# A change to a kernel

A Trainium2 kernel in raw Bass. Each change is traced through the code before it is run; then its result is given, and at the end why.

## The inputs

From the reference program:

~~~python
D_MODEL = 1024
BATCH = 1
SEQ = 512
DEPTH = 2
D_MIX = D_MODEL
CA = D_MIX // 2
A_GROUPS = 8
CONV_WIDTH = 31
CB = D_MIX // 2
GB = 4
DB = CB // GB
CHUNK = 128
N_HEADS = 16
HEAD_DIM = D_MIX // N_HEADS
Q_BLOCK = 128
D_FF = 2816
N_EVEN = (DEPTH + 1) // 2
N_ODD = DEPTH // 2
EPS = 1e-6
kernel_name = "hybrid_conv_gmlp_stickbreaking_macaron"
_drawn_inputs = setup_inputs
def setup_inputs(seed: int = 0) -> dict:
    key = jax.random.key(seed)
    ks = iter(jax.random.split(key, 32))
    f32 = jnp.float32
    def nrm(shape, fan_in):
        return jax.random.normal(next(ks), shape, f32) * (fan_in ** -0.5)
    def gain(shape):
        return 1.0 + 0.02 * jax.random.normal(next(ks), shape, f32)
    def bias(shape, s=0.02):
        return s * jax.random.normal(next(ks), shape, f32)
    return {
        "x": jax.random.normal(next(ks), (BATCH, SEQ, D_MODEL), f32),
        "g_ffn1": gain((DEPTH, D_MODEL)),
        "w_ffn1_gate": nrm((DEPTH, D_MODEL, D_FF), D_MODEL),
        "w_ffn1_up": nrm((DEPTH, D_MODEL, D_FF), D_MODEL),
        "w_ffn1_down": nrm((DEPTH, D_FF, D_MODEL), D_FF),
        "g_mix": gain((DEPTH, D_MODEL)),
        "w_in_ab": nrm((N_EVEN, D_MODEL, 2 * CA + 2 * CB), D_MODEL),
        "conv_w": nrm((N_EVEN, CONV_WIDTH, CA), CONV_WIDTH),
        "conv_b": bias((N_EVEN, CA)),
        "ln_a_g": gain((N_EVEN, CA)),
        "ln_a_b": bias((N_EVEN, CA)),
        "ln_v_g": gain((N_EVEN, GB, DB)),
        "ln_v_b": bias((N_EVEN, GB, DB)),
        "sp_w": nrm((N_EVEN, GB, CHUNK, CHUNK), CHUNK),
        "sp_b": 1.0 + bias((N_EVEN, GB, CHUNK), 0.1),
        "w_out_ab": nrm((N_EVEN, CA + CB, D_MODEL), CA + CB),
        "w_qkv": nrm((N_ODD, D_MODEL, 3 * D_MIX), D_MODEL),
        "w_o": nrm((N_ODD, D_MIX, D_MODEL), D_MIX),
        "g_ffn2": gain((DEPTH, D_MODEL)),
        "w_ffn2_gate": nrm((DEPTH, D_MODEL, D_FF), D_MODEL),
        "w_ffn2_up": nrm((DEPTH, D_MODEL, D_FF), D_MODEL),
        "w_ffn2_down": nrm((DEPTH, D_FF, D_MODEL), D_FF),
        "g_final": gain((D_MODEL,)),
    }
def setup_inputs(seed=0):
    import zlib
    import numpy as np
    out = dict(_drawn_inputs(seed))
    spreads = {}
    factors = {'g_ffn1': 4.817,
     'g_mix': 2.753,
     'conv_b': 3.974,
     'ln_a_g': 7.214,
     'ln_a_b': 7.502,
     'ln_v_g': 7.275,
     'ln_v_b': 7.749,
     'g_ffn2': 6.987,
     'g_final': 2.824}
    for name, (base, spread) in spreads.items():
        noise = np.random.default_rng([zlib.crc32(name.encode()), seed]).standard_normal(out[name].shape)
        drawn = base * np.exp(spread * noise) if base else spread * noise
        out[name] = __import__('jax').numpy.asarray(drawn.astype(out[name].dtype))
    for name, factor in factors.items():
        out[name] = (out[name] * factor).astype(out[name].dtype)
    return out
~~~

## The kernel

This version passes the check below. Parts that the changes do not touch are left out, as marked.

~~~python
from contextlib import ExitStack
import concourse.bass as bass
from concourse import mybir
F32 = mybir.dt.float32
F32R = mybir.dt.float32r
ALU = mybir.AluOpType
ACT = mybir.ActivationFunctionType
AX = mybir.AxisListType
P = 128
S = 512
D = 1024
DT = D // P
TT = S // P
# ... lines 14 to 16 left out
CA = 512
CT = CA // P
TAPS = 31
PAD = TAPS - 1
GB = 4
# ... lines 22 to 31 left out
C_ATT = 3 * FFN_CHUNKS + CONV_CHUNKS
CHUNKS = 4 * FFN_CHUNKS + CONV_CHUNKS + ATT_CHUNKS
NORM_FFN = [0, 2, 3, 5]
NORM_CONV, NORM_ATT, NORM_FINAL = 1, 4, 6
# ... lines 36 to 42 stand in the diff
EXP_LN_SET = 6
def trunk_kernel(nc, x, g_ffn1, w_ffn1_gate, w_ffn1_up, w_ffn1_down, g_mix, w_in_ab, conv_w, conv_b,
                 ln_a_g, ln_a_b, ln_v_g, ln_v_b, sp_w, sp_b, w_out_ab, w_qkv, w_o, g_ffn2,
                 w_ffn2_gate, w_ffn2_up, w_ffn2_down, g_final, out):
    ctx = ExitStack()
    with ctx:
        def sb(name, shape, dt=F32, scope=ctx):
            return scope.enter_context(nc.sbuf_tensor(name, shape, dt))
        def sem(name):
            return ctx.enter_context(nc.semaphore(name))
        x_res = sb("x_res", [P, DT, S])
        xg_hi = sb("xg_hi", [P, DT, S], F32R)
        xg_lo = sb("xg_lo", [P, DT, S], F32R)
# ... lines 56 to 58 left out
        sq = sb("sq", [P, S])
        ssq = sb("ssq", [P, S])
        rms = sb("rms", [P, S])
        rinv = sb("rinv", [P, S])
        tok_rms = sb("tok_rms", [P, TT])
        tok_rinv = sb("tok_rinv", [P, TT])
        ones = sb("ones", [P, P])
# ... lines 66 to 68 left out
        params = sb("params", [P, PARAM_ROWS])
        taps = sb("taps", [P, TAPS * CT])
        eps_col = sb("eps_col", [P, 1])
        ps = ctx.enter_context(nc.psum_tensor("ps", [P, 8, 512], F32))
        with ExitStack() as begin:
            x_tok = sb("x_tok", [P, TT, D], scope=begin)
            param_rows = sb("param_rows", [PARAM_ROWS, P], scope=begin)
            conv_rows = sb("conv_rows", [TAPS * CT, P], scope=begin)
        with ExitStack() as ffn_scope:
            hid_hi = sb("hid_hi", [P, FT, S], F32R, ffn_scope)
            hid_lo = sb("hid_lo", [P, FT, S], F32R, ffn_scope)
            gate = sb("gate", [P, 2, S], scope=ffn_scope)
            up = sb("up", [P, 2, S], scope=ffn_scope)
# ... lines 82 to 97 stand in the diff
            sp_lo = sb("sp_lo", [P, GB, P], F32R, conv_scope)
# ... lines 99 to 104 stand in the diff
            qk_f = sb("qk_f", [P, S], scope=att_scope)
            qk_hi = sb("qk_hi", [P, 2, 2, S], F32R, att_scope)
            qk_lo = sb("qk_lo", [P, 2, 2, S], F32R, att_scope)
            keep = sb("keep", [P, SCORES], scope=att_scope)
            keep_hi = sb("keep_hi", [P, SCORES], F32R, att_scope)
            keep_lo = sb("keep_lo", [P, SCORES], F32R, att_scope)
            prob = sb("prob", [P, SCORES], scope=att_scope)
            prob_hi = sb("prob_hi", [P, SCORES], F32R, att_scope)
            prob_lo = sb("prob_lo", [P, SCORES], F32R, att_scope)
            o_att = sb("o_att", [P, DT, S], scope=att_scope)
        with ExitStack() as end:
            out_tok = sb("out_tok", [P, TT, D], scope=end)
# ... lines 117 to 125 left out
        w_used = sem("w_used")
        x_ready = sem("x_ready")
        xg_hi_made = sem("xg_hi_made")
        xg_lo_made = sem("xg_lo_made")
        x_added = sem("x_added")
# ... lines 131 to 145 left out
        pool_step = sem("pool_step")
        dve_step = sem("dve_step")
        act_step = sem("act_step")
# ... lines 149 to 154 stand in the diff
        v_std_made = sem("v_std_made")
        v_rstd_made = sem("v_rstd_made")
        v_normed = sem("v_normed")
# ... lines 158 to 160 left out
        u_scaled = sem("u_scaled")
# ... lines 162 to 165 left out
        conv_made = sem("conv_made")
        ysum_made = sem("ysum_made")
        y_mean_sum = sem("y_mean_sum")
        y_centred = sem("y_centred")
        y_squared = sem("y_squared")
        ysq_sum_made = sem("ysq_sum_made")
        y_var_sum = sem("y_var_sum")
        y_std_made = sem("y_std_made")
        y_normed = sem("y_normed")
# ... lines 175 to 180 stand in the diff
        proj_summed = sem("proj_summed")
        proj_scaled = sem("proj_scaled")
        proj_hi_made = sem("proj_hi_made")
# ... lines 184 to 214 left out
        def three(pe, to, a_hi, a_lo, b_hi, b_lo, start, stop=False):
            pe.matmul(to, a_hi, b_hi, start=start, stop=False, skip_group_check=True)
            pe.matmul(to, a_hi, b_lo, start=False, stop=False, skip_group_check=True)
            return pe.matmul(to, a_lo, b_hi, start=False, stop=stop, skip_group_check=True)
# ... lines 219 to 290 left out
        def _(pe):
            def sum_squares():
                return pe.matmul(ps[:, 6, :], ones[:, :], ssq[:, :], start=True, stop=True)
            def sum_squares_tok():
                for t in range(TT):
                    mm = pe.matmul(ps[:, 7, t:t + 1], ssq[:, t * P:(t + 1) * P], ones[:, 0:1], start=True, stop=True)
                return mm
            def tile(slot, n):
                return w_hi[:, slot, n * P:(n + 1) * P], w_lo[:, slot, n * P:(n + 1) * P]
            def pair_chunk(slot, banks, norm=None, tok=False, wait_x=None):
                for k in range(DT):
                    if wait_x is not None:
                        pe.wait_ge(xg_lo_made, wait_x * DT + k + 1)
                    for n in range(2):
                        mm = three(pe, ps[:, banks[n], :], *tile(slot, n * DT + k),
# ... lines 306 to 312 left out
            def ffn(n):
# ... lines 314 to 322 left out
                with pe.Fori(0, DT // 2) as i:
                    for q in range(2):
                        pe.wait_ge(x_ready, 2 * i + ((norm + 1) * DT + q - 1))
                        for s in range(2):
                            pe.wait_ge(w_lo_made, 4 * i + (c0 + FT + 2 * q + s + 1))
                            for k in range(HK):
# ... lines 329 to 333 left out
                                mm = three(pe, ps[:, 4 + q, :], *tile(s, k), hid_hi[:, h, :], hid_lo[:, h, :],
                                           start=(h == 0), stop=(h == FT - 1))
                            mm.then_inc(w_used, 1)
            def v_chunk(slot, k0, bank0, stop, wait_x=None):
                for k in range(4):
# ... lines 339 to 341 left out
                    for t in range(TT):
                        mm = three(pe, ps[:, bank0 + t, :], xg_hi[:, k0 + k, t * P:(t + 1) * P],
                                   xg_lo[:, k0 + k, t * P:(t + 1) * P], w_h, w_l,
                                   start=(k0 + k == 0), stop=(k0 + k == DT - 1))
                return mm
# ... lines 347 to 349 left out
            pe.transpose(ps[:, 7, P:P + TAPS * CT], conv_rows[:, :], ident[0:TAPS * CT, 0:TAPS * CT]).then_inc(turned, 1)
            for j in range(DT):
                if j == DT - 1:
                    pe.wait_ge(turned_out, 1)
                for t in range(TT):
                    if j == 0:
                        pe.wait_ge(x_loaded[t], 16)
                    mm = pe.transpose(ps[:, j, t * P:(t + 1) * P], x_tok[:, t, j * P:(j + 1) * P], ident[:, :])
                mm.then_inc(turned, 1)
            pe.wait_ge(x_ready, DT)
            ffn(0)
            c0 = C_CONV
            for i in range(CT):
# ... lines 363 to 367 left out
                pair_chunk(s, (2 * s, 2 * s + 1), NORM_CONV if first else None, first, NORM_CONV if first else None)
            pe.wait_ge(mixer_params, 16 * 4)
            pe.wait_ge(a_val_scaled, 3)
# ... lines 371 to 382 stand in the diff
                pair_chunk(i, (2 * i, 2 * i + 1))
            pe.wait_ge(sp_ready, 1)
            pe.wait_ge(v_centred, TT)
            for g in range(GB):
                for t in range(TT):
                    pe.wait_ge(v_n_lo_made, t + 1)
                    mm = three(pe, ps[:, 4 + g, t * P:(t + 1) * P], v_n_hi[:, t, g * P:(g + 1) * P],
                               v_n_lo[:, t, g * P:(g + 1) * P], sp_hi[:, g, :], sp_lo[:, g, :], start=True, stop=True)
                mm.then_inc(mixed, 1)
# ... lines 392 to 419 stand in the diff
            for n in range(4):
                half, kh = n // 2, n % 2
                pe.wait_ge(w_lo_made, c0 + n + 1)
# ... lines 423 to 425 left out
                mm = v_chunk(n % 2, 4 * kh, 4 * half, kh == 1, NORM_ATT if half == 0 else None)
                mm.then_inc(w_used, 1)
# ... lines 428 to 431 left out
            def project(n):
# ... lines 433 to 438 left out
                for k in range(DT):
                    mm = three(pe, ps[:, 6, :], *tile(slot, (n % 2) * DT + k), xg_hi[:, k, :], xg_lo[:, k, :],
                               start=(k == 0), stop=(k == DT - 1))
                mm.then_inc(w_used if n % 2 else proj_summed, 1)
# ... lines 443 to 445 left out
            def scores(h):
# ... lines 447 to 450 left out
                for b in range(TT):
                    r = slice(r0, r0 + DH)
                    mm = three(pe, zcols(h, b), qk_hi[r, j % 2, 1, b * P:(b + 1) * P],
                               qk_lo[r, j % 2, 1, b * P:(b + 1) * P], qk_hi[r, j % 2, 0, b * P:S],
                               qk_lo[r, j % 2, 0, b * P:S], start=(b < 3))
                mm.then_inc(scores_summed, 1)
            def suffix(h):
                pe.wait_ge(keep_lo_made, h + 1)
                for b in range(TT):
                    for part in (keep_hi, keep_lo):
                        off = KEY_OFF[b]
                        mm = pe.matmul(zcols(h, b), neg_tri[:, :], part[:, off:off + KEY_COLS[b]],
                                       start=False, stop=False, skip_group_check=True)
                        for later in range(b + 1, TT):
                            off = KEY_OFF[later]
                            mm = pe.matmul(zcols(h, b, later - b), neg_ones[:, :],
                                           part[:, off:off + KEY_COLS[later]],
                                           start=False, stop=False, skip_group_check=True)
                mm.then_inc(suffix_summed, 1)
            def attend(h):
# ... lines 471 to 474 left out
                for b in range(TT):
                    off = KEY_OFF[b]
                    cols = slice(off, off + KEY_COLS[b])
                    mm = three(pe, ps[:, 7, b * P:S], v_hi[:, b, j * P:(j + 1) * P], v_lo[:, b, j * P:(j + 1) * P],
                               prob_hi[:, cols], prob_lo[:, cols], start=(b == 0), stop=(b == TT - 1))
                mm.then_inc(att_summed, 1)
            def out_tile(q, bank):
                n, k0 = q // 4, 4 * (q // 8)
                pe.wait_ge(w_lo_made, c0 + 13 + n)
                for k in range(4):
                    pe.wait_ge(o_lo_made, k0 + k + 1)
                    cols = slice((k0 + k) * P, (k0 + k + 1) * P)
                    mm = three(pe, ps[:, bank, :].rearrange("p (t c) -> p t c", t=TT), *tile(n % 2, 4 * k + q % 4),
                               v_hi[:, :, cols], v_lo[:, :, cols], start=(k == 0), stop=(k == 3))
                if q % 4 == 3:
                    mm.then_inc(w_used, 1)
                else:
# ... lines 492 to 498 stand in the diff
            for n in range(3):
                project(n)
            for h in range(HEADS + 2):
# ... lines 502 to 510 left out
                    project(h + 3)
                if h >= 13 and h < 17:
                    out_part(2 * (h - 13) + 1)
            for j in range(DT):
# ... lines 515 to 521 stand in the diff
            sum_squares_tok().then_inc(tok_summed, 1)
            order = [0, 1, 2, 3, 4, 5, 6, 0]
            for t in range(TT):
                for half in range(2):
                    n = 2 * t + half
                    for m in range(4):
# ... lines 528 to 530 left out
                        mm = pe.transpose(ps[:, order[n], m * P:(m + 1) * P],
                                          x_res[:, 4 * half + m, t * P:(t + 1) * P], ident[:, :])
                    mm.then_inc(fin_turned, 1)
        @block.scalar
        def _(act):
            steps = [0]
            def step(ins):
                steps[0] += 1
                ins.then_inc(act_step, 1)
                act.wait_ge(act_step, steps[0])
            def split_hi(c, slot, loads, cols=SLOT):
                act.wait_ge(w_loaded[slot], loads)
                act.wait_ge(w_used, c - 1)
                act.activation(w_hi[:, slot, 0:cols], stage[:, slot, 0:cols], ACT.Copy).then_inc(w_hi_made, 1)
            def split_static(c, cols=SLOT):
                if c < CHUNKS:
                    act.wait_ge(w_loaded[c % 2], 32 * (c // 2 + 1))
                    if c >= 2:
                        act.wait_ge(w_used, c - 1)
                    act.activation(w_hi[:, c % 2, 0:cols], stage[:, c % 2, 0:cols], ACT.Copy).then_inc(w_hi_made, 1)
            def x_tile(n, j, ready):
                act.wait_ge(x_ready, ready)
                act.activation(xg_hi[:, bass.ds(j, 1), :].rearrange("p a s -> p (a s)"),
                               x_res[:, bass.ds(j, 1), :].rearrange("p a s -> p (a s)"), ACT.Copy,
                               scale=params[:, bass.ds(j + GAIN_ROW[n], 1)]).then_inc(xg_hi_made, 1)
            def token_rms(n):
                act.wait_ge(ssq_summed, n + 1)
                act.activation(rms[:, :], ps[:, 6, :], ACT.Sqrt, bias=eps_col[:, 0:1], scale=1.0 / D).then_inc(rms_made, 1)
            def token_rms_tok(n):
                act.wait_ge(tok_summed, n)
                act.activation(tok_rms[:, :], ps[:, 7, 0:TT], ACT.Sqrt, bias=eps_col[:, 0:1],
                               scale=1.0 / D).then_inc(tok_rms_made, 1)
# ... lines 563 to 599 left out
            def final_tile(j, ready):
                act.wait_ge(ssq_added, ready)
                act.activation(x_res[:, bass.ds(j, 1), :].rearrange("p a s -> p (a s)"),
                               x_res[:, bass.ds(j, 1), :].rearrange("p a s -> p (a s)"), ACT.Copy,
                               scale=params[:, bass.ds(j + GAIN_ROW[NORM_FINAL], 1)]).then_inc(y_fin_made, 1)
# ... lines 605 to 617 left out
            for i in range(CT):
                split_static(c0 + i + 1)
                if i == 0:
                    token_rms(NORM_CONV)
# ... lines 622 to 629 stand in the diff
            split_static(c0 + 7)
            act.wait_ge(v_stat_made, 1)
            act.activation(v_stat[:, :, :], v_stat[:, :, :], ACT.Sqrt, bias=eps_col[:, 0:1], scale=1.0 / P).then_inc(v_std_made, 1)
            split_static(c0 + 8)
            for t in range(TT):
                act.wait_ge(v_normed, t + 1)
                act.activation(v_n_hi[:, t, :], v_cen[:, t].rearrange("p g c -> p (g c)"), ACT.Copy).then_inc(v_n_hi_made, 1)
            for g in range(GB):
                act.wait_ge(b_made, g + 1)
                act.activation(ab_hi[:, CT + g, :], u[:, g, :], ACT.Copy).then_inc(b_hi_made, 1)
            split_static(c0 + 9)
            split_static(c0 + 10)
            split_static(c0 + 11)
            for i in range(CT):
# ... lines 644 to 650 stand in the diff
                               bias=params[:, ROW_LN_B + i:ROW_LN_B + i + 1]).then_inc(a_silu, 1)
                act.wait_ge(a_silu, i + 1)
                act.activation(ab_hi[:, i, :], y[:, i, :], ACT.Copy).then_inc(a_hi_made, 1)
            for j in range(4):
                x_tile(2, j, 2 * DT + j + 1)
            split_static(c0 + 12)
            for j in range(4, DT):
                x_tile(2, j, 2 * DT + j + 1)
            ffn(1)
            ffn(2)
            c0 = C_ATT
            for n in range(4):
# ... lines 663 to 666 left out
                if n % 2:
                    half = n // 2
                    act.wait_ge(tok_rinv_made, 2)
                    act.wait_ge(w_used, c0 + n + 1)
                    for t in range(TT):
                        act.activation(v_hi[:, t, half * 512:(half + 1) * 512], ps[:, 4 * half + t, :], ACT.Copy,
                                       scale=tok_rinv[:, t:t + 1]).then_inc(v_hi_made, 1)
            def split_proj(n):
                act.wait_ge(proj_scaled, n + 1)
                act.activation(qk_hi[:, (n // 2) % 2, n % 2, :], qk_f[:, :], ACT.Copy).then_inc(proj_hi_made, 1)
# ... lines 677 to 679 left out
            def split_out(j):
                act.wait_ge(o_copied, 2 * j + 2)
                act.activation(v_hi[:, :, j * P:(j + 1) * P], o_att[:, j, :].rearrange("p (t c) -> p t c", t=TT),
                               ACT.Copy).then_inc(o_hi_made, 1)
# ... lines 684 to 689 left out
            for h in range(HEADS + 2):
                if h < HEADS:
# ... lines 692 to 694 left out
                    step(act.activation(keep[:, :], zall(h), ACT.Abs))
                    step(act.activation(keep[:, :], keep[:, :], ACT.Exp, scale=-1.0))
                    act.activation(keep[:, :], keep[:, :], ACT.Ln, bias=1.0).then_inc(log1p_made, 1)
# ... lines 698 to 720 left out
            for n in range(1, 8, 2):
# ... lines 722 to 725 left out
                act.activation(out_tok[:, t, half * 512:(half + 1) * 512], ps[:, [0, 1, 2, 3, 4, 5, 6, 0][n], :], ACT.Copy,
                               scale=tok_rinv[:, t:t + 1]).then_inc(fin_scaled, 1)
        @block.vector
        def _(dve):
            steps = [0]
            def step(ins):
                steps[0] += 1
                ins.then_inc(dve_step, 1)
                dve.wait_ge(dve_step, steps[0])
                return ins
# ... lines 736 to 739 left out
            def split_static(c, cols=SLOT):
                if c < CHUNKS:
                    split_lo(c, c % 2, cols)
# ... lines 743 to 749 left out
            def add_to_x(j, bank, factor, done):
                xj = x_res[:, bass.ds(j, 1), :].rearrange("p a s -> p (a s)")
                dve.scalar_tensor_tensor(xj, ps[:, bank, :], factor, xj, ALU.mult, ALU.add).then_inc(done, 1)
# ... lines 753 to 760 left out
            def hidden(c_used, count, prev, s):
# ... lines 762 to 764 left out
                dve.tensor_tensor(gate[:, s, :], ps[:, 2 * s, :], rinv[:, :], ALU.mult).then_inc(gate_scaled, 1)
                dve.tensor_tensor(up[:, s, :], ps[:, 2 * s + 1, :], rinv[:, :], ALU.mult).then_inc(up_scaled, 1)
                dve.wait_ge(silu_made, count)
                dve.wait_ge(up_scaled, count)
                dve.tensor_tensor(up[:, s, :], gate[:, s, :], up[:, s, :], ALU.mult).then_inc(gated, 1)
            def ffn(n):
# ... lines 771 to 786 left out
                def down(j, q, next_cols):
# ... lines 788 to 790 left out
                    dve.wait_ge(w_used, 2 * j + (c0 + FT + 2))
                    add_to_x(j, 4 + q, 0.5, x_ready)
# ... lines 793 to 800 left out
            dve.tensor_copy(params[:, :], ps[:, 7, 0:PARAM_ROWS])
            dve.tensor_copy(taps[:, :], ps[:, 7, P:P + TAPS * CT]).then_inc(turned_out, 1)
            dve.wait_ge(turned_out, 1)
            for j in range(DT):
                dve.wait_ge(turned, j + 2)
                dve.tensor_copy(x_res[:, j, :], ps[:, j, :]).then_inc(x_ready, 1)
                if j:
                    x_low(0, j - 1, j)
            x_low(0, DT - 1, DT)
# ... lines 810 to 816 stand in the diff
                    i = min((i for i in tiles if taken[i] < TAPS), key=lambda i: taken[i])
                    k = taken[i]
                    seen, yi = a_pad[:, i, k:k + S], y[:, i, :]
                    w = taps[:, k * CT + i:k * CT + i + 1]
                    if k:
                        dve.wait_ge(dve_step, last[i])
                        ins = dve.scalar_tensor_tensor(yi, seen, w, yi, ALU.mult, ALU.add)
                    else:
                        ins = dve.tensor_scalar(yi, seen, w, params[:, ROW_CONV_B + i:ROW_CONV_B + i + 1],
                                                ALU.mult, ALU.add)
                    taken[i] += 1
                    if taken[i] == TAPS:
                        ins.then_inc(conv_made, 1)
                    else:
                        steps[0] += 1
                        last[i] = steps[0]
                        ins.then_inc(dve_step, 1)
            def gate_pair(i):
                dve.wait_ge(w_used, c0 + i + 1)
                dve.tensor_tensor(g_buf[:, 0, :], ps[:, 2 * (i % 2) + 1, :], rinv[:, :], ALU.mult).then_inc(a_gate_scaled, 1)
                dve.tensor_tensor(g_buf[:, 1, :], ps[:, 2 * (i % 2), :], rinv[:, :], ALU.mult).then_inc(a_val_scaled, 1)
                dve.wait_ge(a_val_scaled, i + 1)
                dve.wait_ge(a_sigmoid, i + 1)
                step(dve.tensor_tensor(a_pad[:, i, PAD:PAD + S], g_buf[:, 0, :], g_buf[:, 1, :], ALU.mult))
            def scale_u(g):
                dve.tensor_tensor(u[:, g, :], ps[:, g, :], rinv[:, :], ALU.mult).then_inc(u_scaled, 1)
            split_static(c0 + 1)
            step(dve.memset(a_pad[:, :, 0:PAD], 0.0))
            invert_rms(NORM_CONV)
            invert_rms_tok(1)
            step(dve.tensor_tensor(rinv2[:, :], tok_rinv[:, :], tok_rinv[:, :], ALU.mult))
            gate_pair(0)
            split_static(c0 + 2)
# ... lines 850 to 865 stand in the diff
                step(dve.tensor_reduce(v_mean[:, t, :], raw, AX.X, ALU.add))
                dve.scalar_tensor_tensor(v_cen[:, t], v_mean[:, t, :].unsqueeze(2).to_broadcast([P, GB, P]), -1.0 / P,
                                         raw, ALU.mult, ALU.add).then_inc(v_centred, 1)
            split_static(c0 + 7)
            for t in range(TT):
                dve.wait_ge(v_squared, t + 1)
                ins = dve.tensor_reduce(v_stat[:, t, :], u[:, t, :].rearrange("p (g c) -> p g c", g=GB), AX.X, ALU.add)
# ... lines 873 to 898 stand in the diff
                                       ps[:, 4 + g, :].rearrange("p (t c) -> p t c", t=TT),
# ... lines 900 to 922 stand in the diff
                dve.wait_ge(y_squared, CT)
                dve.tensor_tensor(y[:, i, :], y[:, i, :], g_buf[:, 1, :], ALU.mult).then_inc(y_normed, 1)
# ... lines 925 to 936 stand in the diff
            c0 = C_ATT
            for n in range(4):
                split_static(c0 + n + 1)
# ... lines 940 to 942 left out
                if n % 2:
                    half = n // 2
                    for t in range(TT):
                        dve.wait_ge(v_hi_made, 4 * half + t + 1)
                        cols = slice(half * 512, (half + 1) * 512)
                        dve.scalar_tensor_tensor(v_lo[:, t, cols], ps[:, 4 * half + t, :], tok_rinv[:, t:t + 1],
                                                 v_hi[:, t, cols].bitcast(F32), ALU.mult,
                                                 ALU.subtract).then_inc(v_lo_made, 1)
            def scale_proj(n):
                if n % 2:
                    dve.wait_ge(w_used, c0 + 5 + n // 2)
                else:
                    dve.wait_ge(proj_summed, n // 2 + 1)
                dve.scalar_tensor_tensor(qk_f[:, :], ps[:, 6, :], 1.0 if n % 2 else DH ** -0.5, rinv[:, :],
                                         ALU.mult, ALU.mult).then_inc(proj_scaled, 1)
            def proj_low(n):
                dve.wait_ge(proj_scaled, n + 1)
                dve.wait_ge(proj_hi_made, n + 1)
                dve.tensor_tensor(qk_lo[:, (n // 2) % 2, n % 2, :], qk_f[:, :],
                                  qk_hi[:, (n // 2) % 2, n % 2, :].bitcast(F32), ALU.subtract).then_inc(proj_lo_made, 1)
# ... lines 963 to 966 left out
            def split_out(j):
                dve.wait_ge(o_hi_made, j + 1)
                cols = slice(j * P, (j + 1) * P)
                dve.tensor_tensor(v_lo[:, :, cols], o_att[:, j, :].rearrange("p (t c) -> p t c", t=TT),
                                  v_hi[:, :, cols].bitcast(F32), ALU.subtract).then_inc(o_lo_made, 1)
            def add_part(q):
                if q % 4 == 3:
                    dve.wait_ge(w_used, c0 + 13 + q // 4)
# ... lines 975 to 981 left out
            for h in range(HEADS + 2):
# ... lines 983 to 988 left out
                elif h == 16:
                    split_static(c0 + 14)
                if h < HEADS:
                    dve.wait_ge(log1p_made, h + 1)
                    dve.scalar_tensor_tensor(keep[:, :], zall(h), 0.0, keep[:, :], ALU.max, ALU.add).then_inc(keep_made, 1)
# ... lines 994 to 997 left out
                if h < HEADS:
# ... lines 999 to 1003 left out
                    dve.tensor_tensor(keep_lo[:, :], keep[:, :], keep_hi[:, :].bitcast(F32),
                                      ALU.subtract).then_inc(keep_lo_made, 1)
                if 1 <= h <= HEADS:
# ... lines 1007 to 1011 left out
                    dve.tensor_tensor(prob_lo[:, :], prob[:, :], prob_hi[:, :].bitcast(F32),
                                      ALU.subtract).then_inc(prob_lo_made, 1)
                if h >= 3 and h % 2:
                    split_out((h - 3) // 2)
            for j in range(DT):
# ... lines 1017 to 1023 stand in the diff
                    dve.wait_ge(o_half_summed, j + 1 - j // 4)
                add_to_x(j, 4 + j % 4, 1.0, x_ready)
                x_low(5, j, 5 * DT + j + 1)
            ffn(3)
            invert_rms_tok(3)
            for n in range(0, 8, 2):
# ... lines 1030 to 1033 left out
                dve.tensor_scalar(out_tok[:, t, half * 512:(half + 1) * 512], ps[:, [0, 1, 2, 3, 4, 5, 6, 0][n], :],
                                  tok_rinv[:, t:t + 1], None, ALU.mult).then_inc(fin_scaled, 1)
        @block.gpsimd
        def _(pool):
            steps = [0]
            def step(ins):
                steps[0] += 1
                ins.then_inc(pool_step, 1)
                pool.wait_ge(pool_step, steps[0])
# ... lines 1043 to 1049 left out
            def square_tile(j, count):
                pool.wait_ge(x_ready, count)
                xj = x_res[:, bass.ds(j, 1), :].rearrange("p a s -> p (a s)")
                pool.tensor_tensor(sq[:, :], xj, xj, ALU.mult).then_inc(sq_made, 1)
                pool.wait_ge(sq_made, count)
                pool.tensor_tensor(ssq[:, :], ssq[:, :], sq[:, :], ALU.add).then_inc(ssq_added, 1)
                pool.wait_ge(ssq_added, count)
            def ffn(n):
                f0, norm = n * FT, NORM_FFN[n]
                with pool.Fori(0, FT // 2) as i:
                    for s in range(2):
                        pool.wait_ge(hid_hi_made, 2 * i + (f0 + s + 1))
                        pool.tensor_tensor(hid_lo[:, bass.ds(2 * i + s, 1), :].rearrange("p a s -> p (a s)"),
                                           up[:, s, :], hid_hi[:, bass.ds(2 * i + s, 1), :].rearrange(
                                               "p a s -> p (a s)").bitcast(F32), ALU.subtract).then_inc(hid_lo_made, 1)
# ... lines 1065 to 1067 left out
            def mask_diagonals(of, compare, count_sem):
                for b in range(TT):
                    at = KEY_OFF[b]
                    ins = pool.affine_select(out=of[:, at:at + P], in_=of[:, at:at + P], compare_op=compare, fill=0.0,
                                             base=0, pattern=[[1, P]], channel_multiplier=-1)
                ins.then_inc(count_sem, 1)
            step(pool.memset(ident[:, :], 0.0))
            pool.affine_select(out=ident[:, :], in_=ident[:, :], compare_op=ALU.not_equal, fill=1.0, base=0,
                               pattern=[[-1, P]], channel_multiplier=1).then_inc(consts_made, 1)
            pool.memset(ones[:, :], 1.0)
            pool.memset(eps_col[:, :], EPS)
            step(pool.memset(neg_ones[:, :].bitcast(F32), -1.0))
            pool.affine_select(out=neg_tri[:, :], in_=neg_ones[:, :].bitcast(F32), compare_op=ALU.is_ge, fill=0.0, base=0,
                               pattern=[[-1, P]], channel_multiplier=1).then_inc(consts_made, 1)
            clear_ssq(0)
# ... lines 1083 to 1088 stand in the diff
                                         pattern=[[1, P]], channel_multiplier=-1)
            step(ins)
            step(pool.tensor_copy(sp_hi[:, :, :], sp_rows[:, :, :]))
            pool.tensor_tensor(sp_lo[:, :, :], sp_rows[:, :, :], sp_hi[:, :, :].bitcast(F32), ALU.subtract).then_inc(sp_ready, 1)
            for t in range(TT):
# ... lines 1094 to 1096 left out
                v4 = v_cen[:, t]
                step(pool.tensor_tensor(v4, v4, v_rstd[:, t, :].unsqueeze(2).to_broadcast([P, GB, P]), ALU.mult))
                vt = v4.rearrange("p g c -> p (g c)")
                step(pool.tensor_tensor(vt, vt, lnv_g[:, :], ALU.mult))
                pool.tensor_tensor(vt, vt, lnv_b[:, :], ALU.add).then_inc(v_normed, 1)
            for g in range(GB):
                pool.wait_ge(b_hi_made, g + 1)
                pool.tensor_tensor(ab_lo[:, CT + g, :], u[:, g, :], ab_hi[:, CT + g, :].bitcast(F32),
# ... lines 1105 to 1114 stand in the diff
            pool.wait_ge(y_squared, 3)
            step(pool.tensor_tensor(sq[:, :], sq[:, :], ysq[2], ALU.add))
            pool.wait_ge(y_squared, 4)
            pool.tensor_tensor(sq[:, :], sq[:, :], ysq[3], ALU.add).then_inc(ysq_sum_made, 1)
# ... lines 1119 to 1137 left out
_OUT = ((1, S, D), "float32")
# ... lines 1139 to 1154 left out
~~~

## The check

Each version is built for the chip and then run in the instruction-level simulator with its race detector on. The run must end, and the outputs must be finite and agree with the reference within bounds. A version can fail by a data race, a semaphore race, a deadlock, NaN or inf, wrong values, a read of memory that it has not written, or a refusal by the build. The simulator fills memory that was never written with NaN and refuses most reads of bytes that still belong to an earlier tile.

## Change 1, to the kernel above

~~~diff
--- before.py
+++ after.py
@@ -36,7 +36,10 @@
 GAIN_ROW = [0, 2 * DT, 4 * DT, DT, 3 * DT, 5 * DT, 6 * DT]
 ROW_LN_G, ROW_LN_B, ROW_CONV_B = 7 * DT, 7 * DT + CT, 7 * DT + 2 * CT
 PARAM_ROWS = 7 * DT + 3 * CT
-TAPS_AT = [10, 10, 10, 12, 6, 6, 6, 6, 10]
+PE_TILE = CT - 1
+PE_TAPS = 31
+DVE_TAPS = TAPS * CT - PE_TAPS
+TAPS_AT = [10, 10, 8, 3, 2, 20, 20, 2, 4]
 KEY_COLS = [S - P * b for b in range(TT)]
 KEY_OFF = [0, 512, 1024, 896]
 SCORES = 1280
@@ -82,16 +85,10 @@
         with ExitStack() as conv_scope:
             a_pad = sb("a_pad", [P, CT, PAD + S], scope=conv_scope)
             y = sb("y", [P, CT, S], scope=conv_scope)
-            u = sb("u", [P, GB, S], scope=conv_scope)
-            v_cen = sb("v_cen", [P, TT, GB, P], scope=conv_scope)
-            v_n_hi = sb("v_n_hi", [P, TT, S], F32R, conv_scope)
-            v_n_lo = sb("v_n_lo", [P, TT, S], F32R, conv_scope)
             v_mean = sb("v_mean", [P, TT, GB], scope=conv_scope)
             v_stat = sb("v_stat", [P, TT, GB], scope=conv_scope)
             v_rstd = sb("v_rstd", [P, TT, GB], scope=conv_scope)
             rinv2 = sb("rinv2", [P, TT], scope=conv_scope)
-            ab_hi = sb("ab_hi", [P, 2 * CT, S], F32R, conv_scope)
-            ab_lo = sb("ab_lo", [P, 2 * CT, S], F32R, conv_scope)
             g_buf = sb("g_buf", [P, 2, S], scope=conv_scope)
             sp_rows = sb("sp_rows", [P, GB, P], scope=conv_scope)
             sp_hi = sb("sp_hi", [P, GB, P], F32R, conv_scope)
@@ -99,6 +96,19 @@
             sp_bias = sb("sp_bias", [P, GB, P], scope=conv_scope)
             lnv_g = sb("lnv_g", [P, S], scope=conv_scope)
             lnv_b = sb("lnv_b", [P, S], scope=conv_scope)
+            with ExitStack() as taps_scope:
+                taps_hi = sb("taps_hi", [P, PE_TAPS], F32R, taps_scope)
+                taps_lo = sb("taps_lo", [P, PE_TAPS], F32R, taps_scope)
+                diag_hi = sb("diag_hi", [P, PE_TAPS, P], F32R, taps_scope)
+                diag_lo = sb("diag_lo", [P, PE_TAPS, P], F32R, taps_scope)
+                a_pad_hi = sb("a_pad_hi", [P, PAD + S], F32R, taps_scope)
+                a_pad_lo = sb("a_pad_lo", [P, PAD + S], F32R, taps_scope)
+            u = sb("u", [P, GB, S], scope=conv_scope)
+            v_cen = sb("v_cen", [P, TT, GB, P], scope=conv_scope)
+            v_n_hi = sb("v_n_hi", [P, TT, S], F32R, conv_scope)
+            v_n_lo = sb("v_n_lo", [P, TT, S], F32R, conv_scope)
+            ab_hi = sb("ab_hi", [P, 2 * CT, S], F32R, conv_scope)
+            ab_lo = sb("ab_lo", [P, 2 * CT, S], F32R, conv_scope)
         with ExitStack() as att_scope:
             v_hi = sb("v_hi", [P, TT, D], F32R, att_scope)
             v_lo = sb("v_lo", [P, TT, D], F32R, att_scope)
@@ -149,6 +159,14 @@
         a_gate_scaled = sem("a_gate_scaled")
         a_val_scaled = sem("a_val_scaled")
         a_sigmoid = sem("a_sigmoid")
+        taps_hi_made = sem("taps_hi_made")
+        taps_lo_made = sem("taps_lo_made")
+        diags_made = sem("diags_made")
+        a_made = sem("a_made")
+        a_pad_hi_made = sem("a_pad_hi_made")
+        a_pad_lo_made = sem("a_pad_lo_made")
+        taps_summed = sem("taps_summed")
+        taps_copied = sem("taps_copied")
         v_centred = sem("v_centred")
         v_squared = sem("v_squared")
         v_stat_made = sem("v_stat_made")
@@ -175,6 +193,7 @@
         a_silu = sem("a_silu")
         a_hi_made = sem("a_hi_made")
         a_lo_made = sem("a_lo_made")
+        mix_summed = sem("mix_summed")
         v_half_summed = sem("v_half_summed")
         v_hi_made = sem("v_hi_made")
         v_lo_made = sem("v_lo_made")
@@ -371,12 +390,19 @@
             for g in range(GB):
                 mm = pe.transpose(ps[:, 0, g * P:(g + 1) * P], sp_rows[:, g, :], ident[:, :])
             mm.then_inc(turned, 1)
+            pe.wait_ge(diags_made, 1)
+            pe.wait_ge(a_pad_lo_made, 1)
+            for k in range(PE_TAPS):
+                mm = three(pe, ps[:, 1, :], diag_hi[:, k, :], diag_lo[:, k, :], a_pad_hi[:, k:k + S],
+                           a_pad_lo[:, k:k + S], start=(k == 0), stop=(k == PE_TAPS - 1))
+            mm.then_inc(taps_summed, 1)
             pe.wait_ge(rms_made, NORM_CONV + 1)
             pe.wait_ge(tok_rms_made, 1)
             for kh in range(2):
                 pe.wait_ge(w_lo_made, c0 + 5 + kh)
                 v_chunk(kh, 4 * kh, 4, kh == 1).then_inc(w_used, 1)
             pe.wait_ge(a_val_scaled, CT)
+            pe.wait_ge(taps_copied, 1)
             pe.wait_ge(turned_out, 2)
             for i in range(2):
                 pe.wait_ge(w_lo_made, c0 + 7 + i)
@@ -392,28 +418,30 @@
             for n in range(4):
                 pe.wait_ge(w_lo_made, c0 + 9 + n)
                 for m in range(4):
-                    j = 4 * n + m
-                    if j < 4:
-                        pe.wait_ge(u_scaled, j + 1)
-                    else:
-                        pe.wait_ge(x_added, min(j - 3, DT))
-                        if j >= DT + 4:
-                            pe.wait_ge(x_ready, NORM_FFN[1] * DT + j - 3 - DT)
+                    j = 4 * (n % 2) + m
+                    if n == 0:
+                        pe.wait_ge(u_scaled, m + 1)
+                    elif n == 1 and m == 2:
+                        pe.wait_ge(y_centred, CT)
+                    elif n == 1 and m == 3:
+                        pe.wait_ge(y_std_made, 1)
                     for k in range(4):
                         src = k + (CT if n < 2 else 0)
                         if n < 2:
                             pe.wait_ge(b_lo_made, k + 1)
                         else:
                             pe.wait_ge(a_lo_made, k + 1)
-                        mm = three(pe, ps[:, j % 4 + (4 if n >= 2 else 0), :], *tile(n % 2, 4 * k + m), ab_hi[:, src, :], ab_lo[:, src, :],
-                                   start=(k == 0), stop=(k == 3))
+                        mm = three(pe, ps[:, j, :], *tile(n % 2, 4 * k + m), ab_hi[:, src, :], ab_lo[:, src, :],
+                                   start=(n < 2 and k == 0), stop=(n >= 2 and k == 3))
+                    if n >= 2 and m < 3:
+                        mm.then_inc(mix_summed, 1)
+                    if n == 0 and m == 1:
+                        pe.wait_ge(ysum_made, 1)
+                        pe.matmul(ps[:, 6, :], ones[:, :], sq[:, :], start=True, stop=True).then_inc(y_mean_sum, 1)
                 mm.then_inc(w_used, 1)
-                if n == 1:
-                    pe.wait_ge(ysum_made, 1)
-                    pe.matmul(ps[:, 4, :], ones[:, :], sq[:, :], start=True, stop=True).then_inc(y_mean_sum, 1)
-                if n == 1:
+                if n == 0:
                     pe.wait_ge(ysq_sum_made, 1)
-                    pe.matmul(ps[:, 5, :], ones[:, :], sq[:, :], start=True, stop=True).then_inc(y_var_sum, 1)
+                    pe.matmul(ps[:, 7, :], ones[:, :], sq[:, :], start=True, stop=True).then_inc(y_var_sum, 1)
             ffn(1)
             ffn(2)
             c0 = C_ATT
@@ -492,7 +520,7 @@
                     mm.then_inc(o_part_summed if q < DT else o_half_summed, 1)
             def out_part(q):
                 if q:
-                    pe.wait_ge(x_added, DT + q)
+                    pe.wait_ge(x_added, q)
                 else:
                     pe.wait_ge(proj_scaled, HEADS)
                 out_tile(q, 6)
@@ -515,7 +543,7 @@
                 if j >= 4:
                     pe.wait_ge(x_ready, NORM_FFN[3] * DT + j - 3)
                 elif j == 2:
-                    pe.wait_ge(x_added, 2 * DT)
+                    pe.wait_ge(x_added, DT)
                 out_tile(DT + j, 4 + j % 4)
             ffn(3)
             pe.wait_ge(ssq_added, (NORM_FINAL + 1) * DT)
@@ -622,8 +650,15 @@
                     token_rms_tok(1)
                 act.wait_ge(a_gate_scaled, i + 1)
                 act.activation(g_buf[:, 0, :], g_buf[:, 0, :], ACT.Sigmoid).then_inc(a_sigmoid, 1)
+                if i == 1:
+                    act.activation(taps_hi[:, :], taps[:, PE_TILE:PE_TAPS * CT:CT], ACT.Copy).then_inc(taps_hi_made, 1)
+            act.wait_ge(a_made, 1)
+            act.activation(a_pad_hi[:, :], a_pad[:, PE_TILE, :], ACT.Copy).then_inc(a_pad_hi_made, 1)
             split_static(c0 + 5)
             split_static(c0 + 6)
+            act.wait_ge(taps_summed, 1)
+            act.activation(y[:, PE_TILE, :], ps[:, 1, :], ACT.Identity,
+                           bias=params[:, ROW_CONV_B + PE_TILE:ROW_CONV_B + PE_TILE + 1]).then_inc(taps_copied, 1)
             for t in range(TT):
                 act.wait_ge(v_centred, t + 1)
                 act.activation(u[:, t, :], v_cen[:, t].rearrange("p g c -> p (g c)"), ACT.Square).then_inc(v_squared, 1)
@@ -644,7 +679,7 @@
                 act.wait_ge(y_centred, i + 1)
                 act.activation(v_cen[:, i].rearrange("p g c -> p (g c)"), y[:, i, :], ACT.Square).then_inc(y_squared, 1)
             act.wait_ge(y_var_sum, 1)
-            act.activation(rms[:, :], ps[:, 5, :], ACT.Sqrt, bias=eps_col[:, 0:1], scale=1.0 / CA).then_inc(y_std_made, 1)
+            act.activation(rms[:, :], ps[:, 7, :], ACT.Sqrt, bias=eps_col[:, 0:1], scale=1.0 / CA).then_inc(y_std_made, 1)
             for i in range(CT):
                 act.wait_ge(y_normed, i + 1)
                 act.activation(y[:, i, :], y[:, i, :], ACT.Silu, scale=params[:, ROW_LN_G + i:ROW_LN_G + i + 1],
@@ -810,7 +845,7 @@
             split_static(0)
             ffn(0)
             c0 = C_CONV
-            taken = [0] * CT
+            taken = [0] * (CT - 1) + [PE_TAPS]
             last = [0] * CT
             def convolve(n, *tiles):
                 for _ in range(n):
@@ -850,16 +885,24 @@
             convolve(TAPS_AT[0], 0)
             gate_pair(1)
             split_static(c0 + 3)
+            dve.wait_ge(taps_hi_made, 1)
+            dve.tensor_tensor(taps_lo[:, :], taps[:, PE_TILE:PE_TAPS * CT:CT], taps_hi[:, :].bitcast(F32),
+                              ALU.subtract).then_inc(taps_lo_made, 1)
             convolve(TAPS_AT[1], 0, 1)
             gate_pair(2)
             split_static(c0 + 4)
             convolve(TAPS_AT[2], 0, 1, 2)
             gate_pair(3)
-            split_static(c0 + 5)
             dve.wait_ge(turned, DT + 2)
             dve.tensor_copy(sp_rows[:, :, :], ps[:, 0, :].rearrange("p (g t) -> p g t", g=GB)).then_inc(turned_out, 1)
-            convolve(TAPS_AT[3], 0, 1, 2, 3)
+            dve.wait_ge(a_pad_hi_made, 1)
+            dve.tensor_tensor(a_pad_lo[:, :], a_pad[:, PE_TILE, :], a_pad_hi[:, :].bitcast(F32),
+                              ALU.subtract).then_inc(a_pad_lo_made, 1)
+            convolve(TAPS_AT[3], 0, 1, 2)
+            split_static(c0 + 5)
+            convolve(TAPS_AT[4], 0, 1, 2)
             split_static(c0 + 6)
+            convolve(TAPS_AT[5], 0, 1, 2)
             dve.wait_ge(w_used, c0 + 6)
             for t in range(TT):
                 raw = ps[:, 4 + t, :].rearrange("p (g c) -> p g c", g=GB)
@@ -873,26 +916,27 @@
             step(ins)
             dve.tensor_tensor(v_stat[:, :, :], v_stat[:, :, :], rinv2[:, :].unsqueeze(2).to_broadcast([P, TT, GB]),
                               ALU.mult).then_inc(v_stat_made, 1)
-            convolve(TAPS_AT[4], 0, 1, 2, 3)
+            convolve(TAPS_AT[7], 0, 1, 2)
             dve.wait_ge(v_std_made, 1)
             step(dve.reciprocal(v_rstd[:, :, :], v_stat[:, :, :]))
             dve.tensor_tensor(v_rstd[:, :, :], v_rstd[:, :, :], tok_rinv[:, :].unsqueeze(2).to_broadcast([P, TT, GB]),
                               ALU.mult).then_inc(v_rstd_made, 1)
-            convolve(TAPS_AT[5], 0, 1, 2, 3)
+            split_static(c0 + 8)
+            convolve(TAPS_AT[8], 0, 1, 2)
             dve.wait_ge(w_used, c0 + 7)
             scale_u(0)
             scale_u(1)
-            split_static(c0 + 8)
             for t in range(TT):
                 dve.wait_ge(v_n_hi_made, t + 1)
                 dve.tensor_tensor(v_n_lo[:, t, :], v_cen[:, t].rearrange("p g c -> p (g c)"),
                                   v_n_hi[:, t, :].bitcast(F32), ALU.subtract).then_inc(v_n_lo_made, 1)
-            convolve(TAPS_AT[6], 0, 1, 2, 3)
+                convolve(TAPS_AT[6] // 4, 0, 1, 2)
             dve.wait_ge(w_used, c0 + 8)
             scale_u(2)
             scale_u(3)
+            convolve(DVE_TAPS + PE_TAPS - sum(taken), 0, 1, 2)
+            split_static(c0 + 9)
             dve.wait_ge(u_scaled, GB)
-            convolve(TAPS_AT[7], 0, 1, 2, 3)
             for g in range(GB):
                 dve.wait_ge(mixed, g + 1)
                 step(dve.tensor_tensor(v_cen[:, g].rearrange("p g c -> p (g c)").rearrange("p (t c) -> p t c", t=TT),
@@ -900,23 +944,12 @@
                                        sp_bias[:, g, :].unsqueeze(1).to_broadcast([P, TT, P]), ALU.add))
                 dve.tensor_tensor(u[:, g, :], u[:, g, :], v_cen[:, g].rearrange("p g c -> p (g c)"),
                                   ALU.mult).then_inc(b_made, 1)
-            split_static(c0 + 9)
-            convolve(TAPS_AT[8], 0, 1, 2, 3)
-            def add_b(lo, hi):
-                for j in range(lo, hi):
-                    if j % 4 == 0:
-                        dve.wait_ge(w_used, c0 + 9 + j // 4)
-                    xj = x_res[:, j, :]
-                    dve.tensor_tensor(xj, ps[:, j % 4, :], xj, ALU.add).then_inc(x_added, 1)
-            add_b(0, 4)
             split_static(c0 + 10)
-            convolve(TAPS * CT - sum(taken), 0, 1, 2, 3)
-            add_b(4, 8)
-            split_static(c0 + 11)
             dve.wait_ge(y_mean_sum, 1)
             for i in range(CT):
-                dve.scalar_tensor_tensor(y[:, i, :], ps[:, 4, :], -1.0 / CA, y[:, i, :], ALU.mult,
+                dve.scalar_tensor_tensor(y[:, i, :], ps[:, 6, :], -1.0 / CA, y[:, i, :], ALU.mult,
                                          ALU.add).then_inc(y_centred, 1)
+            split_static(c0 + 11)
             dve.wait_ge(y_std_made, 1)
             step(dve.reciprocal(g_buf[:, 1, :], rms[:, :]))
             for i in range(CT):
@@ -925,12 +958,14 @@
             for i in range(CT):
                 dve.wait_ge(a_hi_made, i + 1)
                 dve.tensor_tensor(ab_lo[:, i, :], y[:, i, :], ab_hi[:, i, :].bitcast(F32), ALU.subtract).then_inc(a_lo_made, 1)
-            dve.wait_ge(x_added, DT)
             for j in range(DT):
                 if j == 4:
                     split_static(c0 + 12)
-                dve.wait_ge(w_used, c0 + 11 + j // 4)
-                add_to_x(j, 4 + j % 4, 1.0, x_ready)
+                if j % 4 == 3:
+                    dve.wait_ge(w_used, c0 + 11 + j // 4)
+                else:
+                    dve.wait_ge(mix_summed, j + 1 - j // 4)
+                add_to_x(j, j, 1.0, x_ready)
                 x_low(2, j, 2 * DT + j + 1)
             ffn(1)
             ffn(2)
@@ -1017,7 +1052,7 @@
                 if j % 4 == 0:
                     split_static(c0 + 15 + j // 4)
                 if j == 0:
-                    dve.wait_ge(x_added, 2 * DT)
+                    dve.wait_ge(x_added, DT)
                 if j % 4 == 3:
                     dve.wait_ge(w_used, c0 + 15 + j // 4)
                 else:
@@ -1083,6 +1118,12 @@
             for j in range(DT):
                 square_tile(j, j + 1)
             ffn(0)
+            pool.wait_ge(taps_lo_made, 1)
+            for diag, tap in ((diag_hi, taps_hi), (diag_lo, taps_lo)):
+                ins = pool.affine_select(out=diag[:, :, :], in_=tap[:, :].unsqueeze(2).to_broadcast([P, PE_TAPS, P]),
+                                         compare_op=ALU.is_equal, fill=0.0, base=0, pattern=[[0, PE_TAPS], [-1, P]],
+                                         channel_multiplier=1)
+            ins.then_inc(diags_made, 1)
             pool.wait_ge(turned_out, 2)
             for g in range(GB):
                 ins = pool.affine_select(out=sp_rows[:, g, :], in_=sp_rows[:, g, :], compare_op=ALU.is_ge, fill=0.0, base=0,
@@ -1105,10 +1146,10 @@
                                    ALU.subtract).then_inc(b_lo_made, 1)
             pool.wait_ge(conv_made, 2)
             step(pool.tensor_tensor(sq[:, :], y[:, 0, :], y[:, 1, :], ALU.add))
+            pool.wait_ge(taps_copied, 1)
+            step(pool.tensor_tensor(sq[:, :], sq[:, :], y[:, PE_TILE, :], ALU.add))
             pool.wait_ge(conv_made, 3)
-            step(pool.tensor_tensor(sq[:, :], sq[:, :], y[:, 2, :], ALU.add))
-            pool.wait_ge(conv_made, 4)
-            pool.tensor_tensor(sq[:, :], sq[:, :], y[:, 3, :], ALU.add).then_inc(ysum_made, 1)
+            pool.tensor_tensor(sq[:, :], sq[:, :], y[:, 2, :], ALU.add).then_inc(ysum_made, 1)
             ysq = [v_cen[:, i].rearrange("p g c -> p (g c)") for i in range(CT)]
             pool.wait_ge(y_squared, 2)
             step(pool.tensor_tensor(sq[:, :], ysq[0], ysq[1], ALU.add))
~~~

### Trace

1. Hunks in order.
 - Constants: `PE_TILE = 3`, `PE_TAPS = 31`, `DVE_TAPS = 124 - 31 = 93`, new `TAPS_AT`.
 - SBUF: `u`, `v_cen`, `v_n_hi`, `v_n_lo`, `ab_hi`, `ab_lo` move behind a nested `taps_scope` holding `taps_hi/lo`, `diag_hi/lo`, `a_pad_hi/lo`.
 - Semaphores: eight new for the tap path (`a_made` among them), plus `mix_summed`.
 - PE: 31 diagonal products into bank 1; wait on `taps_copied`; the mixer output goes to banks 0 to 7 with a and b halves accumulated together; the mean goes to bank 6, the variance to bank 7.
 - PE/DVE attention: `x_added` thresholds drop by 8.
 - ACT: makes `taps_hi`, `a_pad_hi`, copies bank 1 to `y[:, 3, :]`, reads bank 7 for the variance.
 - DVE: `taken` starts at `[0, 0, 0, 31]`; `taps_lo`, `a_pad_lo`; rescheduled `convolve` calls; `add_b` gone; the final add waits on `mix_summed`.
 - Pool: builds the diagonals, adds `y[:, PE_TILE, :]` to the sum after `taps_copied`.

2. SBUF overlay. In `conv_scope`, before `taps_scope`: `a_pad` 8672, `y` 8192, three small 64 B tensors and `rinv2` 16 B, `g_buf` 4096, four sp tensors 8192, `lnv_g/b` 4096, about 33.4 KB. The tap tensors take 2·124 + 2·15872 + 2·2168 = 36328 B; the six moved tensors take 4·8192 + 2·16384 = 65536 B over the same start. The scope peak is therefore unchanged. Does a later tensor overwrite a live diagonal? The first writer of the overlay is DVE into `v_cen`, after `dve.wait_ge(w_used, c0 + 6)`. PE raises that count in `v_chunk(...).then_inc(w_used, 1)`, issued after the 31 tap products, and the Trainium skill says matmuls start and complete in program order. ACT writes `u` only after `v_centred`. That overlay closes.

3. Overlay against `ffn(0)`. `taps_hi` sits near byte 33.4 K, inside `hid_hi` (0 to 45056). ACT writes it at `i == 1` after `a_gate_scaled` reaches 2, which DVE raises after `w_used` c0 + 2, later than the last hidden read of `ffn(0)`. Pool's diagonals follow `taps_lo_made`, which follows `taps_hi_made`. The DMA loads of the moved `sp_rows`, `lnv_g` and others have their waits in left-out lines; nothing is concluded on them.

4. Tap slices. `taps[:, PE_TILE:PE_TAPS * CT:CT]` is 3, 7, ..., 123: 31 elements, matching `k * CT + i` with i = 3. The select value is p - c for every k, so `is_equal` keeps the diagonal. Both input and output are SBUF, as Pool needs. The input is F32R without a bitcast; whether the builder minds is not settled by any printed line. The product gives `y[c, s] = sum_k tap[c, k] * a_pad[c, k + s]`, S = 512 columns, one bank.

5. Bank 1. Its last earlier reader is `gate_pair(2)`, reading `2 * (2 % 2) + 1 = 1`. PE passes `a_val_scaled` 3 first, and the value instruction comes after the gate one on the FIFO Vector queue. After the taps, `pe.wait_ge(taps_copied, 1)` stands before the u pairs overwrite banks 0 to 3. No collision there.

6. The chain that feeds the tap products. Which instruction supplies each new semaphore?
 - `taps_hi_made`: ACT at `i == 1`.
 - `taps_lo_made`: DVE after `split_static(c0 + 3)`.
 - `diags_made`: Pool, on the last select.
 - `a_pad_hi_made`: ACT, on the copy of `a_pad[:, PE_TILE, :]`, behind `act.wait_ge(a_made, 1)`.
 - `a_pad_lo_made`: DVE, behind `dve.wait_ge(a_pad_hi_made, 1)`.
 - `taps_summed`: PE after k = 30.
 - `taps_copied`: ACT.
 - `a_made`: the natural producer is the write of tile 3 in `gate_pair(3)`. That function prints as `step(dve.tensor_tensor(a_pad[:, i, PAD:PAD + S], g_buf[:, 0, :], g_buf[:, 1, :], ALU.mult))`, and `step` does `ins.then_inc(dve_step, 1)` only.

7. Could another line raise `a_made`? The name is introduced by the diff as `a_made = sem("a_made")`, so no old left-out line can use it. Among the added lines it occurs twice: the declaration and the ACT wait. The calls `gate_pair(2)` and `gate_pair(3)` stand as context, unchanged, and the body of `gate_pair` lies outside every hunk. No increment exists, and the semaphore stays at 0.

8. The consequence by engine. ACT finishes its four gate iterations, then stops at `act.wait_ge(a_made, 1)` with the value 0. DVE completes `gate_pair(3)`, since `a_sigmoid` reaches 4 first, waits for `turned` at DT + 2, which PE supplies by transposing `sp_rows`, then stops at `dve.wait_ge(a_pad_hi_made, 1)`. PE stops at `pe.wait_ge(a_pad_lo_made, 1)`. Pool builds the diagonals, does the `sp_rows` work and then starves on later values. No engine can move any other, whatever the schedule.

9. Remaining places, briefly. DVE taps total 93: the scheduled calls give 10 + 10 + 8 + 3 + 2 + 20 + 2 + 4 + 4·5 = 79, and the remainder call gives 93 + 31 - (79 + 31) = 14. `mix_summed` is raised three times per n >= 2: at j = 4 the wait is 5 - 1 = 4, the first of the second group, which agrees. Removing `add_b` drops 8 from `x_added`, consistent with `x_added` at q and at DT. In banks 0 to 3 the n = 2 products use `start=False` over the n = 0 sums, in the same columns; in banks 6 and 7 the statistics are read before the m = 2 and m = 3 groups by the waits on `y_centred` and `y_std_made`. The Pool sum adds tile 3 after `taps_copied`, before tile 2, and all four tiles are counted.

10. Weighing. Steps 2 to 5 and 9 leave only left-out DMA waits and the F32R select input open. Step 7 gives a wait with no producer, met on every schedule before any output. The forecast is a hang in the conv phase, with ACT held at `a_made` and DVE and PE held behind it.

Verdict before the run: it deadlocks (chance of passing: 3 in 100).

### Result

The version deadlocked.

~~~text
DeadlockException: Deadlock detected!
simulate(): machine quiescent with 53 timeline(s) still parked — deadlock:
  core 0 I-1144: parked on SemWait { wait: SyncWait { sync_type: semaphore, id: 144, ant_name: Some("a_pad_lo_made"), wait_mode: sem_ge_imm, wait_value: Some(1), wait_reg: None }, receive_overhead_ns: 29 }
  core 0 I-1161: parked on De
~~~

## Trying a fix

Step 7: no instruction raises `a_made`, so the parked `a_pad_lo_made` wait for 1 (semaphore 144) is PE's; the message is cut after it. `gate_pair(3)` must signal. The same kind of slip stands in ACT's splits `c0 + 9` and `c0 + 11`, and `ffn(1)` likely reuses unread banks.

~~~diff
--- before.py
+++ after.py
@@ -443,4 +443,5 @@
                     pe.wait_ge(ysq_sum_made, 1)
                     pe.matmul(ps[:, 7, :], ones[:, :], sq[:, :], start=True, stop=True).then_inc(y_var_sum, 1)
+            pe.wait_ge(x_ready, (NORM_FFN[1] + 1) * DT)
             ffn(1)
             ffn(2)
@@ -670,10 +671,9 @@
                 act.wait_ge(v_normed, t + 1)
                 act.activation(v_n_hi[:, t, :], v_cen[:, t].rearrange("p g c -> p (g c)"), ACT.Copy).then_inc(v_n_hi_made, 1)
+            split_static(c0 + 9)
             for g in range(GB):
                 act.wait_ge(b_made, g + 1)
                 act.activation(ab_hi[:, CT + g, :], u[:, g, :], ACT.Copy).then_inc(b_hi_made, 1)
-            split_static(c0 + 9)
             split_static(c0 + 10)
-            split_static(c0 + 11)
             for i in range(CT):
                 act.wait_ge(y_centred, i + 1)
@@ -681,4 +681,5 @@
             act.wait_ge(y_var_sum, 1)
             act.activation(rms[:, :], ps[:, 7, :], ACT.Sqrt, bias=eps_col[:, 0:1], scale=1.0 / CA).then_inc(y_std_made, 1)
+            split_static(c0 + 11)
             for i in range(CT):
                 act.wait_ge(y_normed, i + 1)
@@ -873,5 +874,10 @@
                 dve.wait_ge(a_val_scaled, i + 1)
                 dve.wait_ge(a_sigmoid, i + 1)
-                step(dve.tensor_tensor(a_pad[:, i, PAD:PAD + S], g_buf[:, 0, :], g_buf[:, 1, :], ALU.mult))
+                ins = dve.tensor_tensor(a_pad[:, i, PAD:PAD + S], g_buf[:, 0, :], g_buf[:, 1, :], ALU.mult)
+                if i == PE_TILE:
+                    ins.then_inc(a_made, 1)
+                    dve.wait_ge(a_made, 1)
+                else:
+                    step(ins)
             def scale_u(g):
                 dve.tensor_tensor(u[:, g, :], ps[:, g, :], rinv[:, :], ALU.mult).then_inc(u_scaled, 1)
~~~

Tile 3 now raises `a_made`. Two hidden cycles also go: DVE splits `c0 + 9` before `b_made`, while ACT split it after; ACT's split `c0 + 11` needs the n = 1 products, which need `y_std_made`. `x_ready` at 24 holds `ffn(1)` until every mixer bank is added, as `x_ready` at DT does for `ffn(0)`. DVE's adds need nothing later from PE. The risk left is a third fault in left-out lines, such as the DMA waits of moved tensors. Chance of passing: 77 in 100.

The patched version passed the check.

The pass confirms that `a_made` and the moved splits end the hang; on a chip the patched version was not run. No run tested a hunk alone. The PE wait for `x_ready` at 24 rests on a guess at the left-out lines of `ffn` and `x_low`, and no run shows a need for it. It is more order than the hang asks for, and gives up the overlap of PE's first `ffn(1)` products with DVE's adds. The try's remark that `ffn(1)` likely reuses unread banks is doubtful. DVE splits chunk c0 + 12, the first that `ffn(1)` uses, only at `j == 4`, after it has added banks 0 to 3. Its `hidden` reads the gate and up sums from just those banks. That split likely orders the reuse already, but the lines that would settle it are left out.

## Why change 1 failed

The rule comes from the code: a `wait_ge` for a count above 0 passes only if instructions raise its semaphore to that count, and the increments it needs must not themselves depend on the wait. Before the change only DVE read tile 3, so `dve_step` was enough.

The other two waits have producers, but each producer stands behind its own waiter:
- `b_made` and the high part of chunk c0 + 9. This cycle is likely; the body of DVE's `split_lo` is left out. Before the change DVE also split that chunk after `b_made`.
- `w_used` at c0 + 10, which PE raises at the end of n = 1. PE now waits for `ysq_sum_made` already after n = 0, and that sum needs ACT's `y_squared`, later than the c0 + 11 split. Before the change PE finished n = 1 first.

A chip would hang too: nothing raises `a_made` there either, and the Trainium skill's page on debugging hangs lists unsatisfiable waits as a cause.

The trace in hindsight. The forecast of the trace was right. Steps 6 and 7 decided it, by looking for the producer of `a_made`; step 8 names the PE wait in the message. Step 10 is false: "leave only left-out DMA waits and the F32R select input open". The order of `split_static` against `b_made` and `y_squared` was open as well, and the `y_squared` cycle follows from printed lines. Step 9 took the wait on `y_std_made` as protection for bank 7 without asking whether it could be met. The patched version has neither cycle. Its pass also shows that the checker accepts the F32R select input. The totals 36328, 65536, 79 and 14 recount correctly.

To carry over. When a change adds semaphores and reorders staged work, find the instruction that raises each new one. Then walk every `split_static` in the reordered stage, moved or not, on both ACT and DVE against the waits around it, asking whether everything it waits for can arrive first: on ACT the `w_loaded` and `w_used` counts, and on DVE the high part that ACT makes.
